# A change to a kernel

A Trainium2 kernel in raw Bass. Each change is traced through the code before it is run; then its result is given, and at the end why.

## The inputs

From the reference program:

~~~python
D_MODEL = 1024
BATCH = 1
SEQ = 1024
DEPTH = 1
CHUNK = 64
Q_BLOCK = 128
D_MIX = D_MODEL
GLA_WIDTH = D_MIX // 2
GLA_HEADS = 4
GLA_DV = GLA_WIDTH // GLA_HEADS
GLA_DK = GLA_DV // 2
GLA_LOWRANK = 16
GLA_TAU = 16.0
DIFF_WIDTH = D_MIX - GLA_WIDTH
DIFF_HEADS = 4
DIFF_DV = DIFF_WIDTH // DIFF_HEADS
DIFF_DQK = DIFF_DV // 2
ROPE_DIM = DIFF_DQK // 4
ROPE_THETA = 500000.0
MEM_LEN = 256
CROSS_HEADS = 4
CROSS_DH = D_MODEL // CROSS_HEADS
EPS = 1e-6
GLA_QK = GLA_HEADS * GLA_DK
DIFF_QK = DIFF_HEADS * 2 * DIFF_DQK
IN_SPLITS = (GLA_QK, GLA_QK, GLA_WIDTH, GLA_WIDTH, GLA_LOWRANK,
             DIFF_QK, DIFF_QK, DIFF_WIDTH, DIFF_WIDTH)
D_IN = 2 * GLA_QK + 2 * GLA_WIDTH + GLA_LOWRANK + 2 * DIFF_QK + 2 * DIFF_WIDTH
kernel_name = "hybrid_gla_diffattn_parallel_heads"
_drawn_inputs = setup_inputs
def setup_inputs(seed: int = 0) -> dict:
    key = jax.random.key(seed)
    ks = jax.random.split(key, 24)
    f32 = jnp.float32
    nrm = lambda k, shape, scale: jax.random.normal(k, shape, f32) * scale
    x = jax.random.normal(ks[0], (BATCH, SEQ, D_MODEL), f32)
    mem = jax.random.normal(ks[1], (BATCH, MEM_LEN, D_MODEL), f32)
    start = jax.random.randint(ks[2], (BATCH, 1), 0, 1024, dtype=jnp.int32)
    positions = (start + jnp.arange(SEQ, dtype=jnp.int32)[None, :]).astype(jnp.int32)
    return {
        "x": x,
        "mem": mem,
        "positions": positions,
        "norm_mix_w": 1.0 + nrm(ks[3], (DEPTH, D_MODEL), 0.02),
        "w_in": nrm(ks[4], (DEPTH, D_MODEL, D_IN), D_MODEL ** -0.5),
        "w_alpha2": nrm(ks[5], (DEPTH, GLA_LOWRANK, GLA_QK), GLA_LOWRANK ** -0.5),
        "b_alpha2": nrm(ks[6], (DEPTH, GLA_QK), 0.1),
        "gla_norm_w": 1.0 + nrm(ks[7], (DEPTH, GLA_DV), 0.02),
        "lam_q1": nrm(ks[8], (DEPTH, DIFF_DQK), 0.1),
        "lam_k1": nrm(ks[9], (DEPTH, DIFF_DQK), 0.1),
        "lam_q2": nrm(ks[10], (DEPTH, DIFF_DQK), 0.1),
        "lam_k2": nrm(ks[11], (DEPTH, DIFF_DQK), 0.1),
        "diff_norm_w": 1.0 + nrm(ks[12], (DEPTH, DIFF_DV), 0.02),
        "w_out": nrm(ks[13], (DEPTH, D_MIX, D_MODEL), D_MIX ** -0.5),
        "norm_cross_w": 1.0 + nrm(ks[14], (DEPTH, D_MODEL), 0.02),
        "norm_mem_w": 1.0 + nrm(ks[15], (DEPTH, D_MODEL), 0.02),
        "w_cq": nrm(ks[16], (DEPTH, D_MODEL, D_MODEL), D_MODEL ** -0.5),
        "w_ckv": nrm(ks[17], (DEPTH, D_MODEL, 2 * D_MODEL), D_MODEL ** -0.5),
        "w_co": nrm(ks[18], (DEPTH, D_MODEL, D_MODEL), D_MODEL ** -0.5),
        "final_norm_w": 1.0 + nrm(ks[19], (D_MODEL,), 0.02),
    }
def setup_inputs(seed=0):
    import zlib
    import numpy as np
    out = dict(_drawn_inputs(seed))
    spreads = {}
    factors = {'norm_mix_w': 3.011,
     'b_alpha2': 3.294,
     'gla_norm_w': 7.163,
     'lam_k1': 8.0,
     'lam_q2': 8.0,
     'diff_norm_w': 8.0,
     'norm_cross_w': 8.0,
     'norm_mem_w': 8.0,
     'final_norm_w': 2.838}
    for name, (base, spread) in spreads.items():
        noise = np.random.default_rng([zlib.crc32(name.encode()), seed]).standard_normal(out[name].shape)
        drawn = base * np.exp(spread * noise) if base else spread * noise
        out[name] = __import__('jax').numpy.asarray(drawn.astype(out[name].dtype))
    for name, factor in factors.items():
        out[name] = (out[name] * factor).astype(out[name].dtype)
    return out
~~~

## The kernel

This version passes the check below. Parts that the changes do not touch are left out, as marked.

~~~python
import math
from contextlib import ExitStack
import numpy as np
from concourse import mybir
F32 = mybir.dt.float32
F32R = mybir.dt.float32r
BF16 = mybir.dt.bfloat16
I32 = mybir.dt.int32
U32 = mybir.dt.uint32
ALU = mybir.AluOpType
ACT = mybir.ActivationFunctionType
AX = mybir.AxisListType
P = 128
S, D, M = 1024, 1024, 256
TT, KT, MT = S // P, D // P, M // P
EPS = 1e-6
CH = 64
GH, GDK, GDV, RANK = 4, 64, 128, 16
DH_N, DQK, DV = 4, 64, 128
XH, XD = 4, 256
ROPE, THETA = 16, 500000.0
LAM_INIT = 0.8 - 0.6 * math.exp(0.0)
NPAIR = GH // 2
NCH = S // CH
GLA_STEPS, DIFF_STEPS = NPAIR * TT, DH_N * TT
NEG = -1e30
C_GQ, C_GK, C_GV, C_GG, C_GA, C_DQ = 0, 256, 512, 1024, 1536, 1552
WC = 512
NW = 13
NRAW = 4
NSTAGE = 4
NV = 11
GROUPS = [("gqk",)] + [("gla", p) for p in range(NPAIR)] + [("diff", h) for h in range(DH_N)]
GROUPS += [("ck", 0), ("ck", 1), ("cv", 0), ("cv", 1), ("out", 0), ("out", 1)]
GROUPS += [("cq", 0), ("cq", 1), ("cq", 0), ("co", 0), ("co", 1), ("cq", 1), ("co", 0), ("co", 1)]
PROJ_SPLIT = [GLA_STEPS + n for n in (2, 3, 4, TT + 4, 2 * TT + 4)]
SIDE_BANK = [GLA_STEPS + n for n in (2, 4, TT + 4, 2 * TT + 4)]
def group_stages():
    use = [[("G0", n, k) for n in range(2) for k in range(KT)]]
    use += [[("proj", p * TT + t) for t in range(TT)] for p in range(NPAIR)]
    use += [[("proj", GLA_STEPS + h * TT + t) for t in range(TT)] for h in range(DH_N)]
    use += [[("K", 4 * g + c) for c in range(4)] for g in range(2)]
    use += [[("V", g, m) for m in range(MT)] for g in range(2)]
    use += [[("X", g, t) for t in range(TT)] for g in range(2)]
    asked = [[[("Q", half, 2 * g + c // 2, c % 2) for c in range(4)] for g in range(2)] for half in range(2)]
    mapped = [[[("C", half, g, t) for t in range(TT // 2)] for g in range(2)] for half in range(2)]
    return use + [*asked[0], asked[1][0], *mapped[0], asked[1][1], *mapped[1]]
def stages():
    def tr(t):
        return [("tr", t, 0), ("tr", t, 1)]
    def normed(t):
        return [("sq", t), ("scale", t)]
    def busy(part, n):
        return [("busy", part, n)]
    plan = [("zeros",), *normed(0), *normed(1), ("sq", 2), *busy(0, 24), ("tr", 0, 0), ("pos",), ("scale", 2), ("tr", 0, 1)]
    plan += [*busy(1, 2), ("tr", 1, 0), ("vec",), ("tr", 1, 1), *busy(2, 6), ("sq", 3), ("w", 0), ("tr", 2, 0), ("scale", 3)]
    plan += [("tr", 2, 1), *busy(3, 10), ("G0h", 0), ("w", 1), *tr(3), ("G0h", 1), ("w", 2), ("const",)]
    plan += [*normed(4), ("w", 3), *normed(5), ("ga", 0)]
    plan += [("G0", 0, 0), ("z", 0), *normed(6), ("w", 4), *normed(7), ("gate", 0), ("G0", 0, 1), *tr(4)]
    plan += [("w", 5), ("G0", 0, 2), *tr(5), ("w", 6), ("gsum", 0), ("G0", 0, 3), *tr(6), ("w", 7), ("G0", 0, 4), *tr(7)]
    plan += [("gexp", 0), ("G0", 0, 5), ("gdec", 0), ("w", 8), ("G0", 0, 6), ("w", 9), ("G0", 0, 7), ("w", 10)]
    plan += [("G0e", 0, c) for c in range(4)]
    plan += [("ga", 1), *normed(TT), ("w", 11), ("G0", 1, 0), ("z", 1), ("w", 12), ("ang",), ("gate", 1), ("G0", 1, 1)]
    plan += [*normed(TT + 1), ("G0", 1, 2), *tr(TT), ("w", 13), ("gsum", 1), ("G0", 1, 3), ("w", 14)]
    plan += [("G0", 1, 4), *tr(TT + 1), ("gexp", 1), ("w", 15), ("gdec", 1), ("G0", 1, 5), ("glaprep",), ("qk", 0)]
    plan += [("G0", 1, 6), ("kdT", 0), ("G0", 1, 7), ("sin",)] + [("G0e", 1, c) for c in range(4)]
    plan.extend([("rope",), ("proj", 0), ("gmul", 0)])
    for s in range(GLA_STEPS):
        plan.append(("scp", s))
        if s:
            plan.append(("ovar", s - 1))
        plan.extend([("sc", s), ("kv", s)])
        if s + 1 < GLA_STEPS:
            plan.extend([("qk", s + 1), ("kdT", s + 1)])
# ... lines 75 to 80 left out
    def turned_maps(i):
        return [("T", i, g) for g in range(i % TT // 4 + 1)]
    def turned_tile(n):
        more = [("loadm", (n + 2) % TT, (n + 2) // TT)] if n + 2 < 2 * TT else []
        return [("MT", n % TT, n // TT), *more]
    last = DIFF_STEPS - 1
# ... lines 87 to 134 left out
    def query(u, d):
        return ("Q", u // XH, u % XH, d)
    def split(u, d):
        return ("Qe", u // XH, u % XH, d)
    def head(kind, u):
        return (kind, u // XH, u % XH)
    def turned(u):
        return [(*head("PT", u), m) for m in range(MT)]
    def mixed_values(u):
        return [(*head("O", u), d) for d in range(2)]
    def attend(u):
        plan.extend([query(u + 1, 0), head("SC", u)] + (turned(u - 1) if u % XH else []))
        plan.extend([split(u + 1, 0), head("soft", u), query(u + 1, 1), split(u + 1, 1)])
        plan.extend(mixed_values(u - 1) if u % XH else [])
# ... lines 149 to 151 left out
    last = XH - 1
# ... lines 153 to 164 left out
    last = 2 * XH - 1
# ... lines 166 to 186 left out
        elif stage[0] in ("Q", "K"):
            n = place[(stage[0] + "e", *stage[1:])]
        return plan[n]
    after = {}
    for g in range(2, len(use)):
        before = use[g - 1]
# ... lines 193 to 217 left out
PLAN = with_weights(stages())
SEEN = {}
NTH = {}
# ... lines 221 to 223 left out
def at(kind, *which):
    return NTH[(kind, *which)]
def rings(kinds):
    out = {}
    for stage in PLAN:
        if stage[0] in kinds:
            out[stage] = len(out)
    return out
TQK_BANK = [1, 7] + [7 if i % TT < 4 else 1 for i in range(DIFF_STEPS - 2)]
TR = rings({"T", "MT", "HT", "PT"})
def ring_bank(stage):
    if stage[0] == "T":
        return 6 + stage[2]
    return 7 if stage[0] == "MT" and not stage[2] else 6 + TR[stage] % 2
RELOADS = [stage for stage in PLAN if stage[0] == "MT"]
RELOAD = {stage: n for n, stage in enumerate(RELOADS)}
PJ = rings({"K", "V", "X", "Q", "O", "C"})
PJ_BANKS = (0, 2, 3, 1)
GROUP_OF = {stage: g for g, use in enumerate(group_stages()) for stage in use}
FIRST_USE = {use[0] for use in group_stages()} | {("Ca", 1, 0, 0)}
LAST_USE = {use[-1] for use in group_stages()}
SPLIT = rings({"Ke", "V", "Qe", "O"})
# ... lines 246 to 256 left out
    before, held = {}, {}
# ... lines 258 to 264 left out
LATE_BANK, LATE_BEFORE = late_banks()
def own_signals(kinds):
    count, out = 0, {}
    for stage in PLAN:
        if stage[0] in kinds:
            count += stage not in LAST_USE
            out[stage] = count
    return out
PROJ_DONE = own_signals({"proj"})
LATE_DONE = own_signals({"K", "V", "X", "Q", "O", "C"})
def new_states(s):
    n = 2 * (s % TT) + 1
    return [n, n + 1] if n + 1 < NCH else [n]
def state_no(s, n):
    return s // TT * (NCH - 1) + n
def wait(eng, sem, value):
    if value > 0:
        eng.wait_ge(sem, value)
def build(nc, a, out):
    with ExitStack() as ctx:
        def sb(name, shape, dt=F32, stack=ctx):
            return stack.enter_context(nc.sbuf_tensor(name, shape, dt))
        def sem(name):
            return ctx.enter_context(nc.semaphore(name))
        bank0 = ctx.enter_context(nc.psum_tensor("bank0", [P, 512], F32))
        bank1 = ctx.enter_context(nc.psum_tensor("bank1", [P, 512], F32))
        wide = ctx.enter_context(nc.psum_tensor("banks2to5", [P, 4, 512], F32))
        last2 = ctx.enter_context(nc.psum_tensor("banks6to7", [P, 2, 512], F32))
        banks = [bank0[:, :], bank1[:, :]] + [wide[:, j, :] for j in range(4)] + [last2[:, j, :] for j in range(2)]
        actT_hi = sb("actT_hi", [P, KT, S], F32R)
        actT_lo = sb("actT_lo", [P, KT, S], F32R)
# ... lines 296 to 336 left out
        gate = sb("gate", [P, 512], F32, part1)
# ... lines 338 to 340 left out
        pv_f = sb("pv_f", [P, 2, P], F32, part1)
        zone_z = ExitStack()
        q_dec = sb("q_dec", [P, NPAIR, S], F32, zone_z)
        k_inv = sb("k_inv", [P, NPAIR, S], F32, zone_z)
        k_end = sb("k_end", [P, NPAIR, S], F32, zone_z)
        zone_z.close()
        qkT_hi = sb("qkT_hi", [P, 2, S], F32R, part1)
        qkT_lo = sb("qkT_lo", [P, 2, S], F32R, part1)
        prob = sb("prob", [P, 2, S], F32, part1)
        zone_a = ExitStack()
        stage_in = sb("stage_in", [P, NSTAGE, D], F32, zone_a)
        g_u = sb("g_u", [P, NPAIR, 512], F32, zone_a)
        g_l = sb("g_l", [P, NPAIR, 512], F32, zone_a)
        g_keep = sb("g_keep", [P, 512], F32, zone_a)
        ga_raw = sb("ga_raw", [P, KT, RANK], F32, zone_a)
        ga_both = sb("ga_both", [P, KT, 2 * RANK], F32R, zone_a)
        gaT = sb("gaT", [2 * RANK, 512], F32, zone_a)
        wa2 = sb("wa2", [2 * RANK, GH * GDK], F32, zone_a)
        vec_rows = sb("vec_rows", [28, P], F32, zone_a)
        pos_i = sb("pos_i", [TT, P], I32, zone_a)
        pos_rows = sb("pos_rows", [TT, P], F32, zone_a)
        zone_a.close()
        dv2 = sb("dv2", [P, NV, 2, P], F32R, part1)
        qk_tok = sb("qk_tok", [P, 2, 4, DQK], F32, part1)
        zone_b = ExitStack()
        q_hi = sb("q_hi", [P, 2, 4, CH], F32R, zone_b)
        q_lo = sb("q_lo", [P, 2, 4, CH], F32R, zone_b)
        k_hi = sb("k_hi", [P, 2, P], F32R, zone_b)
        k_lo = sb("k_lo", [P, 2, P], F32R, zone_b)
        ke_hi = sb("ke_hi", [P, 2, P], F32R, zone_b)
        ke_lo = sb("ke_lo", [P, 2, P], F32R, zone_b)
        v2 = sb("v2", [P, 2, 2, 256], F32R, zone_b)
        sc_f = sb("sc_f", [P, 2, P], F32, zone_b)
# ... lines 374 to 391 left out
        cq_hi = sb("cq_hi", [P, 2, 512], F32R)
        cq_lo = sb("cq_lo", [P, 2, 512], F32R)
        cpT_hi = sb("cpT_hi", [P, MT, 512], F32R)
        cpT_lo = sb("cpT_lo", [P, MT, 512], F32R)
        tile_b = sb("tile_b", [P, D])
        x_res = sb("x_res", [P, TT, D])
        cv_hi = sb("cv_hi", [P, MT, D], F32R)
        cv_lo = sb("cv_lo", [P, MT, D], F32R)
        sb("above_prT", [P, 256])
        ck_hi = sb("ck_hi", [P, KT, M], F32R)
        ck_lo = sb("ck_lo", [P, KT, M], F32R)
        tile_a = sb("tile_a", [P, D])
        mixed = nc.dram_tensor("mixed", (S, D), F32, kind="Internal").ap()
        d_vec = sem("vectors_loaded")
        d_ga = sem("gate_weights_loaded")
        d_lam = sem("lambda_vectors_loaded")
        pos_dve, vec_pe, vec_dve = sem("position_rows"), sem("vectors_turned"), sem("vectors_ready")
        d_stage = [sem(f"input_tile_loaded{j}") for j in range(NSTAGE)]
        d_raw = [sem(f"weight_loaded{j}") for j in range(NRAW)]
        d_mixg = [sem(f"gla_mix_stored{j}") for j in range(2)]
        d_mixd = [sem(f"diff_mix_stored{j}") for j in range(4)]
        d_tile = [sem(f"mixed_tile_loaded{j}") for j in range(2)]
        d_xres = [sem(f"residual_loaded{j}") for j in range(TT)]
        d_fw = sem("final_weights_loaded")
        d_out = sem("out_stored")
        pool_c = sem("pool_consts")
        dve_c = sem("dve_consts")
        act_c = sem("act_consts")
        dve_step = sem("dve_step")
        act_step = sem("act_step")
        sq_sum, var_ok, rs_ok, scaled = sem("in_squares"), sem("in_var"), sem("in_rsqrt"), sem("in_scaled")
        ga_pool = sem("gate_weights_split")
        tr_pe, tr_act, tr_dve = sem("inT_pe"), sem("inT_hi"), sem("inT_lo")
        w_act, w_dve, w_used = sem("w_hi_ready"), sem("w_lo_ready"), sem("w_used")
        ga_pe, ga_dve = sem("gaT_pe"), sem("gaT_copied")
# ... lines 427 to 449 left out
        w_in = a["w_in"][0].rearrange("(k p) n -> k p n", p=P)
# ... lines 451 to 472 left out
        def cols(t, n=1):
            return slice(t * P, (t + n) * P)
        def input_bank(t, kk):
            return banks[2 * (t % 2) + kk]
        def input_dest(t, kk):
            hi, lo, c = (actT_hi, actT_lo, cols(t)) if t < TT else (memT_hi, memT_lo, cols(t - TT))
            return hi[:, 4 * kk:4 * kk + 4, c], lo[:, 4 * kk:4 * kk + 4, c]
# ... lines 480 to 493 left out
        def query_keys(i):
            c = cols(i % TT)
            return qkT_hi[:, :, c], qkT_lo[:, :, c], banks[TQK_BANK[i]][:, 0:256].rearrange("p (j c) -> p j c", j=2)
        def late_job(stage):
            kind, *w = stage
            ps = banks[LATE_BANK[stage]]
            if kind == "K":
                return ck_hi[:, w[0], :], ck_lo[:, w[0], :], ps[:, 0:M], None
            if kind == "V":
                c = slice(WC * w[0], WC * w[0] + WC)
                return cv_hi[:, w[1], c], cv_lo[:, w[1], c], ps, None
            if kind == "Q":
                return cq_hi[:, w[2], :], cq_lo[:, w[2], :], ps, XD ** -0.5
            d = 2 * w[1] + w[2]
            return actT_hi[:, d, 512:1024], actT_lo[:, d, 512:1024], ps, None
        def proj_bank(s):
            return banks[5] if s in SIDE_BANK else bank0[:, :]
        def matmuls_done(stage):
            if stage in LAST_USE:
                return w_used, (GROUP_OF[stage] + 1) * KT
            if stage[0] == "proj":
                return pj_pe, PROJ_DONE[stage]
            return pr_pe, LATE_DONE[stage]
        block = ctx.enter_context(nc.Block())
        @block.sync
        def _(sp):
            def load_input(t):
                src = a["x"][0, cols(t), :] if t < TT else a["mem"][0, cols(t - TT), :]
                sp.dma_start(stage_in[:, t % NSTAGE, :], src).then_inc(d_stage[t % NSTAGE], 16)
            def load_weight(n):
                if n < len(GROUPS) * KT:
                    src, _ = weight_tile(n)
                    dst = w_raw[:, n % NRAW, :]
                    if len(src.shape) == 3:
                        dst = dst.rearrange("p (j c) -> p j c", j=src.shape[1])
                    sp.dma_start(dst, src).then_inc(d_raw[n % NRAW], 16)
            for t in range(3):
                load_input(t)
            for dst, src in (
                (vec_rows[0:8, :], a["norm_mix_w"][0].rearrange("(k p) -> k p", p=P)),
                (vec_rows[8:16, :], a["norm_cross_w"][0].rearrange("(k p) -> k p", p=P)),
                (vec_rows[16:24, :], a["norm_mem_w"][0].rearrange("(k p) -> k p", p=P)),
                (vec_rows[24:25, :], a["gla_norm_w"]),
                (vec_rows[25:26, :], a["diff_norm_w"]),
                (vec_rows[26:28, :], a["b_alpha2"][0].rearrange("(k p) -> k p", p=P)),
                (pos_i[:, :], a["positions"][0].rearrange("(t p) -> t p", p=P)),
            ):
                sp.dma_start(dst, src).then_inc(d_vec, 16)
            load_weight(0)
            load_input(3)
            load_weight(1)
            for dst, src in (
                (ga_raw[:, :, :], a["w_in"][0, :, C_GA:C_DQ].rearrange("(k p) r -> p k r", p=P)),
                (wa2[0:RANK, :], a["w_alpha2"][0]),
                (wa2[RANK:2 * RANK, :], a["w_alpha2"][0]),
            ):
                sp.dma_start(dst, src).then_inc(d_ga, 16)
            for n in range(2, NRAW):
                load_weight(n)
            for stage in PLAN:
                kind, *w = stage
                if kind == "tr" and w[1] == 1 and w[0] + NSTAGE < TT + MT:
                    sp.wait_ge(tr_pe, at("tr", w[0], 1))
                    load_input(w[0] + NSTAGE)
                elif kind == "w":
                    if w[0] + NRAW < len(GROUPS) * KT:
                        sp.wait_ge(w_dve, w[0] + 1)
                        load_weight(w[0] + NRAW)
                    if w[0] == 7:
                        for j, name in enumerate(("lam_q1", "lam_k1", "lam_q2", "lam_k2")):
                            sp.dma_start(lam_in[:, j, :], a[name].partition_broadcast(P)[:, 0, :]).then_inc(d_lam, 16)
                elif kind == "ofin":
                    s = w[0]
                    p, t = divmod(s, TT)
                    sp.wait_ge(of_dve, at("ofin", s))
                    sp.dma_start(mixed[cols(t), 256 * p:256 * p + 256],
                                 mix_out[:, 256 * (s % 2):256 * (s % 2) + 256]).then_inc(d_mixg[s % 2], 16)
                elif kind == "pvfin":
                    i = w[0]
                    h, t = divmod(i, TT)
                    sp.wait_ge(pf_dve, at("pvfin", i))
                    sp.dma_start(mixed[cols(t), GH * GDV + P * h:GH * GDV + P * h + P],
                                 mix_out[:, P * (i % 4):P * (i % 4) + P]).then_inc(d_mixd[i % 4], 16)
                elif kind == "loadm":
                    t, kk = w
                    n = RELOAD[("MT", t, kk)]
                    if n >= 2:
                        sp.wait_ge(ring_pe, TR[RELOADS[n - 2]] + 1)
                    if kk == 0:
                        for j in range(2):
                            sp.wait_ge(d_mixg[j], 16 * GLA_STEPS // 2)
                    else:
                        i = DIFF_STEPS - TT + t
                        sp.wait_ge(d_mixd[i % 4], 16 * (i // 4 + 1))
                    sp.dma_start(tile_a[:, 512 * (n % 2):512 * (n % 2) + 512],
                                 mixed[cols(t), 512 * kk:512 * kk + 512]).then_inc(d_tile[n % 2], 16)
                elif kind == "loadx":
                    if w[0] == 0:
                        sp.wait_ge(pf_dve, DIFF_STEPS)
                    sp.dma_start(x_res[:, w[0], :], a["x"][0, cols(w[0]), :]).then_inc(d_xres[w[0]], 16)
                elif kind == "loadw":
                    for j in range(4):
                        sp.wait_ge(d_mixd[j], 16 * DIFF_STEPS // 4)
                    sp.dma_start(tile_b[:, :], a["final_norm_w"].partition_broadcast(P)).then_inc(d_fw, 16)
                elif kind == "fin":
                    sp.wait_ge(fo_dve, at("fin", w[0]))
                    sp.dma_start(out[0, cols(w[0]), :], x_res[:, w[0], :]).then_inc(d_out, 16)
                elif kind == "end":
                    t = w[0]
                    sp.wait_ge(fo_dve, TT)
                    sp.dma_start(out[0, cols(t), 0:WC], x_res[:, t, 0:WC]).then_inc(d_out, 16)
                    sp.wait_ge(fo_act, 1)
                    sp.dma_start(out[0, cols(t), WC:D], tile_a[:, WC:D]).then_inc(d_out, 16)
            sp.wait_ge(d_out, 16 * (TT + 1))
        @block.gpsimd
        def _(pool):
            pool.memset(ident[:, :], 0.0).then_inc(pool_c, 1)
            pool.memset(gla_mask[:, :], 1.0).then_inc(pool_c, 1)
            pool.memset(neg_half[:, :], -0.5).then_inc(pool_c, 1)
            pool.wait_ge(pool_c, 3)
            pool.affine_select(out=ident[:, :], in_=ident[:, :], compare_op=ALU.not_equal, fill=1.0,
                               base=0, pattern=[[-1, P]], channel_multiplier=1).then_inc(pool_c, 1)
            pool.affine_select(out=gla_mask[:, :], in_=gla_mask[:, :], compare_op=ALU.is_ge, fill=0.0,
                               base=0, pattern=[[1, P]], channel_multiplier=-1).then_inc(pool_c, 1)
            pool.wait_ge(pool_c, 5)
            pool.memset(gla_mask[0:CH, CH:P], 0.0).then_inc(pool_c, 1)
            def rsqrt(dst, src, n, sem_in, value, sem_out):
                pool.wait_ge(sem_in, value)
                pool.tensor_tensor(dst, src, neg_half[:, 0:n], ALU.pow).then_inc(sem_out, 1)
            for stage in PLAN:
                kind, *w = stage
                if kind == "const":
                    pool.wait_ge(d_ga, 16 * 3)
                    pool.wait_ge(vec_dve, 1)
                    pool.tensor_tensor(ga_raw[:, :, :], ga_raw[:, :, :],
                                       nw_mix[:, :].unsqueeze(2).to_broadcast([P, KT, RANK]),
                                       ALU.mult).then_inc(ga_pool, 1)
                    pool.wait_ge(ga_pool, 1)
                    pool.tensor_copy(ga_both[:, :, 0:RANK], ga_raw[:, :, :]).then_inc(ga_pool, 1)
                    pool.wait_ge(ga_pool, 2)
                    pool.tensor_tensor(ga_both[:, :, RANK:2 * RANK], ga_raw[:, :, :],
                                       ga_both[:, :, 0:RANK].bitcast(F32), ALU.subtract).then_inc(ga_pool, 1)
                elif kind == "sq":
                    c = slice(w[0], w[0] + 1)
                    rsqrt(rs_in[:, c], var_in[:, c], 1, var_ok, at("sq", w[0]), rs_ok)
                elif kind == "o":
                    j = w[0] % 2
                    rsqrt(rs_o[:, j, :], var_o[:, j, :], 2, o_dve, at("o", w[0]), o_pool)
                elif kind == "PV":
                    j = w[0] % 2
                    rsqrt(rs_o[:, j, 0:1], var_o[:, j, 0:1], 1, pv_dve, at("PV", w[0]), pv_pool)
                elif kind == "nsq":
                    c = slice(w[0], w[0] + 1)
                    rsqrt(rs_x[:, c], var_x[:, c], 1, n_dve, at("nsq", w[0]), n_pool)
                elif kind == "fin":
                    c = slice(TT + w[0], TT + w[0] + 1)
                    rsqrt(rs_x[:, c], var_x[:, c], 1, f_dve, at("fin", w[0]), f_pool)
# ... lines 651 to 654 left out
        def _(act):
            steps = [0]
            def then_wait(ins):
                steps[0] += 1
                ins.then_inc(act_step, 1)
                act.wait_ge(act_step, steps[0])
            squared = []
            def square(src, total, sem_done, value):
                if squared:
                    act.wait_ge(*squared.pop())
                n = src.shape[-1]
                act.activation(junk[:, 0:n], src, ACT.Square, accum_out=total).then_inc(sem_done, 1)
                squared.append((sem_done, value))
            def copy(dst, src, scale=1.0):
                return act.activation(dst, src, ACT.Copy, scale=scale)
            for stage in PLAN:
# ... lines 671 to 695 left out
                elif kind == "gate":
# ... lines 697 to 703 left out
                    act.wait_ge(z_act, n + 1)
                    then_wait(act.activation(g_l[:, :, :], g_u[:, :, :], ACT.Abs))
                    then_wait(act.activation(g_l[:, :, :], g_l[:, :, :], ACT.Exp, scale=-1.0))
                    act.activation(g_l[:, :, :], g_l[:, :, :], ACT.Ln, bias=1.0).then_inc(ls_act, 1)
                elif kind == "gexp":
# ... lines 709 to 715 left out
                elif kind == "qk":
                    s = w[0]
                    p, t = divmod(s, TT)
                    if s == 0:
                        act.wait_ge(prep_dve, 1)
                        act.wait_ge(g0_dve, 4)
                        act.wait_ge(tr_pe, at("tr", TT + 1, 1))
                    if s >= 2:
                        act.wait_ge(o_pe, at("o", s - 2))
# ... lines 725 to 860 left out
        def _(dve):
            steps = [0]
            def then_wait(ins):
                steps[0] += 1
                ins.then_inc(dve_step, 1)
                dve.wait_ge(dve_step, steps[0])
            def lo_part(dst, src, hi, scale=None):
                if scale is None:
                    return dve.tensor_tensor(dst, src, hi.bitcast(F32), ALU.subtract)
                return dve.scalar_tensor_tensor(dst, src, scale, hi.bitcast(F32), ALU.mult, ALU.subtract)
            for stage in PLAN:
                kind, *w = stage
                if kind == "zeros":
                    dve.memset(row_pick[:, :], 0.0)
                    dve.memset(row_neg[:, :], 0.0)
                    then_wait(dve.memset(g_keep[:, :], 1.0))
                    for r in (0, DQK):
                        dve.memset(row_pick[r:r + 1, 0:CH], 1.0)
                        dve.memset(row_neg[r:r + 1, :], NEG)
                    then_wait(dve.memset(g_keep[:, :].rearrange("p (j c) -> p j c", c=CH)[:, :, 0], 0.0))
                elif kind == "pos":
                    dve.wait_ge(d_vec, 16 * 7)
                    dve.tensor_copy(pos_rows[:, :], pos_i[:, :]).then_inc(pos_dve, 1)
                elif kind == "vec":
                    dve.wait_ge(vec_pe, 1)
                    then_wait(dve.tensor_copy(vecs[:, :], banks[5][:, 0:28]))
                    dve.tensor_copy(pos_f[:, :], banks[5][:, 28:36]).then_inc(vec_dve, 1)
                elif kind == "ang":
                    dve.wait_ge(d_lam, 16 * 4)
                    then_wait(dve.tensor_tensor(lam_pr[:, :, :], lam_in[:, 0:4:2, :], lam_in[:, 1:4:2, :], ALU.mult))
                    dve.tensor_reduce(lam_s[:, 0:2], lam_pr[:, :, :], AX.X, ALU.add).then_inc(dve_c, 1)
                    dve.wait_ge(vec_dve, 1)
                    inv = (THETA ** (-np.arange(0, ROPE, 2, dtype=np.float32) / ROPE)).astype(np.float32)
                    for j in range(ROPE // 2):
                        last = dve.tensor_scalar(ang[:, :, j], pos_f[:, :], float(inv[j]), None, ALU.mult)
                    then_wait(last)
                    then_wait(dve.tensor_scalar(ang_k[:, :, :], ang[:, :, :], 1.0 / (2 * math.pi), None, ALU.mult))
                    then_wait(dve.tensor_copy(ang_f[:, :, :], ang_k[:, :, :]))
                    turn1 = 6.28125
                    turn2 = round((2 * math.pi - turn1) * 2 ** 17) / 2 ** 17
                    turn3 = 2 * math.pi - turn1 - turn2
                    for part in (turn1, turn2, turn3):
                        then_wait(dve.scalar_tensor_tensor(ang[:, :, :], ang_f[:, :, :], -part, ang[:, :, :],
                                                           ALU.mult, ALU.add))
                    dve.tensor_scalar(ang2[:, 0, :, :], ang[:, :, :], math.pi / 2, None, ALU.add)
                    then_wait(dve.tensor_copy(ang2[:, 1, :, :], ang[:, :, :]))
                    for op, by in ((ALU.is_gt, math.pi), (ALU.is_lt, -math.pi)):
                        then_wait(dve.tensor_scalar(ang_w[:, :, :, :], ang2[:, :, :, :], by, None, op))
                        then_wait(dve.scalar_tensor_tensor(ang2[:, :, :, :], ang_w[:, :, :, :], -2 * by,
                                                           ang2[:, :, :, :], ALU.mult, ALU.add))
                    dve.tensor_scalar(ang2[:, :, :, :], ang2[:, :, :, :], 3.1415925, -3.1415925,
                                      ALU.min, ALU.max).then_inc(dve_c, 1)
                elif kind == "rope":
# ... lines 914 to 922 left out
                    dve.wait_ge(act_c, 2)
                    then_wait(dve.scalar_tensor_tensor(neg_lam[:, :], lam_s[:, 3:4], -LAM_INIT, lam_s[:, 2:3],
                                                       ALU.add, ALU.subtract))
                elif kind == "sq":
# ... lines 927 to 932 left out
                    dve.wait_ge(rs_ok, at("sq", t))
                    dve.tensor_scalar(stage_in[:, t % NSTAGE, :], stage_in[:, t % NSTAGE, :], rs_in[:, t:t + 1], None,
                                      ALU.mult).then_inc(scaled, 1)
                elif kind == "tr":
                    hi, lo = input_dest(*w)
                    dve.wait_ge(tr_act, at(*stage))
                    lo_part(lo, input_bank(*w).rearrange("p (j c) -> p j c", j=4), hi).then_inc(tr_dve, 1)
                elif kind == "w":
                    n = w[0]
                    dve.wait_ge(w_act, n + 1)
                    _, scale = weight_tile(n)
                    lo_part(w_lo[:, n % NW, :], w_raw[:, n % NRAW, :], w_hi[:, n % NW, :],
                            scale).then_inc(w_dve, 1)
                elif kind == "ga":
                    dve.wait_ge(ga_pe, at(*stage))
                    dve.tensor_copy(gaT[:, :], banks[3][0:2 * RANK, :]).then_inc(ga_dve, 1)
                elif kind == "gsum":
                    n = w[0]
                    dve.wait_ge(ls_act, n + 1)
                    then_wait(dve.scalar_tensor_tensor(g_u[:, :, :], g_u[:, :, :], 0.0, g_l[:, :, :],
                                                       ALU.min, ALU.subtract))
                    for p in range(NPAIR):
                        last = dve.tensor_tensor_scan(g_l[:, p, :], g_keep[:, :], g_u[:, p, :], 0.0,
                                                      ALU.mult, ALU.add)
                    last.then_inc(gG_dve, 1)
                    dve.wait_ge(gG_dve, n + 1)
                    G = g_l[:, :, :].rearrange("p a (j c) -> p (a j) c", c=CH)
                    dve.tensor_tensor(g_u[:, :, :].rearrange("p a (j c) -> p (a j) c", c=CH),
                                      G[:, :, CH - 1:CH].to_broadcast([P, NCH, CH]), G,
                                      ALU.subtract).then_inc(gD_dve, 1)
                elif kind == "gdec":
                    n = w[0]
# ... lines 965 to 984 left out
                elif kind == "glaprep":
                    dve.wait_ge(pool_c, 6)
                    dve.wait_ge(tr_pe, at("tr", TT + 1, 1))
                    dve.wait_ge(tr_act, at("tr", TT + 1, 1))
                    dve.wait_ge(z_pe, 2)
                    dve.wait_ge(ga_pe, 2)
# ... lines 991 to 994 left out
                elif kind == "qk":
# ... lines 996 to 998 left out
                    lo_part(q_lo[:, s % 2, 0:4:3, :], q_dec[:, p, cols(t)].rearrange("p (j c) -> p j c", j=2),
                            q_hi[:, s % 2, 0:4:3, :])
                    lo_part(k_lo[:, s % 2, :], k_inv[:, p, cols(t)], k_hi[:, s % 2, :]).then_inc(qk_dve, 1)
                elif kind == "kdT":
                    s = w[0]
                    dve.wait_ge(kd_act, s + 1)
                    lo_part(ke_lo[:, s % 2, :], bank1[:, 0:P], ke_hi[:, s % 2, :]).then_inc(kd_dve, 1)
                elif kind == "proj" and w[0] < GLA_STEPS:
                    s = w[0]
                    dve.wait_ge(pj_act, s + 1)
                    lo_part(v2[:, s % 2, 1, :], bank0[:, 0:256], v2[:, s % 2, 0, :]).then_inc(v_dve, 1)
                elif kind == "gmul":
                    s = w[0]
# ... lines 1012 to 1021 left out
                elif kind == "sc":
                    s = w[0]
                    dve.wait_ge(sc_act, s + 1)
                    lo_part(sc_lo[:, :, :], sc_f[:, :, :], sc_hi[:, :, :]).then_inc(sc_dve, 1)
                elif kind == "kv":
                    s = w[0]
# ... lines 1028 to 1039 left out
                    for n in new_states(s):
                        dve.wait_ge(st_act, state_no(s, n))
                        lo_part(st2[:, n % 4, 1, :], state[:, n % 2, :], st2[:, n % 4, 0, :]).then_inc(stl_dve, 1)
                elif kind == "o":
                    s = w[0]
# ... lines 1045 to 1063 left out
                elif kind == "proj":
# ... lines 1065 to 1082 left out
                    dve.tensor_tensor(rot_s[:, :, h:ROPE], ps[:, :, 0:h], sn[:, :, h:ROPE], ALU.mult)
                    then_wait(dve.tensor_tensor(rot_c[:, :, :], ps[:, :, 0:ROPE], cs, ALU.mult))
                    dve.tensor_tensor(rot, rot_c[:, :, :], rot_s[:, :, :], ALU.add).then_inc(pj_dve, 1)
                elif kind == "TQK":
                    hi, lo, ps = query_keys(w[0])
                    dve.wait_ge(tq_act, w[0] + 1)
                    lo_part(lo, ps, hi).then_inc(tq_dve, 1)
                elif kind in ("T", "MT", "HT", "PT"):
                    hi, lo, ps = ring_job(stage)
                    dve.wait_ge(ring_act, TR[stage] + 1)
                    lo_part(lo, ps, hi).then_inc(ring_dve, 1)
                elif kind == "max":
                    i = w[0]
                    n = P * (i % TT + 1)
                    dve.wait_ge(s_pe, i + 1)
                    both = wide[:, :, :].rearrange("p (m j) c -> p m (j c)", m=2)[:, :, 0:n]
                    then_wait(dve.tensor_reduce(neg_max[:, i % 2, :], both, AX.X, ALU.max, negate=True))
                    dve.tensor_scalar(neg_maxs[:, i % 2, :], neg_max[:, i % 2, :], DQK ** -0.5, None,
                                      ALU.mult).then_inc(s_max, 1)
                elif kind == "comb":
# ... lines 1103 to 1107 left out
                    dve.scalar_tensor_tensor(eps_sum[:, j:j + 1], exp_sum[:, j, 0:1], EPS, exp_sum[:, j, 0:1],
                                             ALU.mult, ALU.mult)
                    then_wait(dve.scalar_tensor_tensor(map_ratio[:, :], inv_sum[:, :], exp_sum[:, j, 0:1],
                                                       neg_lam[:, :], ALU.mult, ALU.mult))
                    dve.scalar_tensor_tensor(prob[:, 0, 0:n], prob[:, 1, 0:n], map_ratio[:, :],
# ... lines 1113 to 1134 left out
                elif kind in ("Ke", "V", "Qe", "O"):
                    job = (kind[0], *w) if kind in ("Ke", "Qe") else stage
                    hi, lo, ps, scale = late_job(job)
                    dve.wait_ge(pr_act, SPLIT[stage] + 1)
                    lo_part(lo, ps, hi, scale).then_inc(pr_dve, 1)
                elif kind in ("X", "C"):
                    g, t = w[-2], w[-1] + (4 * w[0] if kind == "C" else 0)
# ... lines 1142 to 1152 left out
                elif kind == "SC":
                    dve.wait_ge(x_pe, at(*stage))
                    four = wide[:, 2:4, :].rearrange("p j (i c) -> p (j i) c", c=M)
                    then_wait(dve.tensor_reduce(x_negmax[:, :], four, AX.X, ALU.max, negate=True))
                    rs = rs_x[:, 4 * w[0]:4 * w[0] + 4]
                    dve.wait_ge(n_pool, at("nsq", 4 * w[0] + 3))
                    dve.tensor_tensor(x_negmaxs[:, :], x_negmax[:, :], rs, ALU.mult).then_inc(x_max, 1)
                elif kind == "soft":
                    dve.wait_ge(x_act, at(*stage))
                    then_wait(dve.reciprocal(x_inv[:, :], x_sum[:, :]))
                    pr = tile_a[:, :].rearrange("p (j c) -> p j c", c=M)
                    dve.tensor_tensor(pr, pr, x_inv[:, :].unsqueeze(2).to_broadcast([P, 4, M]),
# ... lines 1165 to 1195 left out
        def _(pe):
            def mm3(dst, l_hi, l_lo, r_hi, r_lo, start, stop):
                pe.matmul(dst, l_hi, r_hi, start=start, stop=False)
                pe.matmul(dst, l_hi, r_lo, start=False, stop=False)
                return pe.matmul(dst, l_lo, r_hi, start=False, stop=stop)
            def project(stage, dst, stationary, moving, first=0, end=KT):
                g = GROUP_OF[("C", *stage[1:]) if stage[0] == "Ca" else stage]
                for k in range(first, end):
# ... lines 1204 to 1213 left out
            def signal(ins, stage, sem_done):
                if stage not in LAST_USE:
                    ins.then_inc(sem_done, 1)
            def weights(c, n=P):
                return lambda k, slot: (w_hi[:, slot, c:c + n], w_lo[:, slot, c:c + n])
            def activations(c):
                return lambda k, slot: (actT_hi[:, k, c], actT_lo[:, k, c])
            def memory_tokens(c):
                return lambda k, slot: (memT_hi[:, k, c], memT_lo[:, k, c])
            def late_bank(stage):
                if LATE_BEFORE[stage] is not None:
                    pe.wait_ge(pr_dve, PJ[LATE_BEFORE[stage]] + 1)
                return banks[LATE_BANK[stage]]
# ... lines 1227 to 1239 left out
            for stage in PLAN:
# ... lines 1241 to 1249 left out
                    pe.transpose(banks[5][:, 0:28], vec_rows[:, :], ident[0:28, 0:28])
                    pe.transpose(banks[5][:, 28:36], pos_rows[:, :], ident[0:TT, 0:TT]).then_inc(vec_pe, 1)
                elif kind == "tr":
                    t, kk = w
                    pe.wait_ge(scaled, at("scale", t))
                    wait(pe, tr_dve, at(*stage) - 4)
                    if t % 2 and t > 3:
                        pe.wait_ge(z_act, 1 + (t > TT))
                    for j in range(4):
                        last = pe.transpose(input_bank(t, kk)[:, cols(j)], stage_in[:, t % NSTAGE, cols(4 * kk + j)],
                                            ident[:, :])
                    last.then_inc(tr_pe, 1)
                elif kind == "ga":
                    n = w[0]
                    pe.wait_ge(ga_pool, 3)
                    pe.wait_ge(d_ga, 16 * 3)
                    pe.wait_ge(tr_dve, at("tr", 4 * n + 3, 1))
                    wait(pe, z_act, n)
                    c = slice(512 * n, 512 * n + 512)
                    for k in range(KT):
                        pe.matmul(banks[3][0:2 * RANK, :], ga_both[:, k, :], actT_hi[:, k, c],
                                  start=k == 0, stop=False)
                        last = pe.matmul(banks[3][0:2 * RANK, :], ga_both[:, k, :], actT_lo[:, k, c],
                                         start=False, stop=k == KT - 1)
                    last.then_inc(ga_pe, 1)
                elif kind == "z":
                    n = w[0]
                    pe.wait_ge(ga_dve, n + 1)
                    for p in range(NPAIR):
                        last = pe.matmul(banks[2 + p], wa2[:, cols(p)], gaT[:, :], start=True, stop=True)
                    last.then_inc(z_pe, 1)
                elif kind == "G0h":
                    k = w[0]
                    if k == 0:
                        pe.wait_ge(tr_dve, at("tr", 1, 1))
                        pe.wait_ge(vec_dve, 1)
                    pe.wait_ge(w_dve, k + 1)
                    for c in range(4):
                        mm3(banks[4 + c][:, 0:256], w_hi[:, k, cols(c)], w_lo[:, k, cols(c)],
                            actT_hi[:, k, 0:256], actT_lo[:, k, 0:256], k == 0, False)
                elif kind == "G0":
                    n, k = w
                    half = ("G0h", k) in NTH and n == 0
                    t = slice(512 * n + 256 * half, 512 * n + 512)
                    if k == 0:
                        pe.wait_ge(tr_dve, at("tr", 4 * n + 3, 1))
                    if n == 0:
                        pe.wait_ge(w_dve, k + 1)
# ... lines 1298 to 1306 left out
                elif kind == "kdT":
                    s = w[0]
                    p, t = divmod(s, TT)
                    if s == 0:
                        pe.wait_ge(g0_dve, 4)
                        pe.wait_ge(tr_dve, at("tr", TT, 1))
                    wait(pe, kd_dve, s)
                    pe.transpose(bank1[:, 0:P], k_end[:, p, cols(t)], ident[:, :]).then_inc(kd_pe, 1)
                elif kind == "proj":
# ... lines 1316 to 1318 left out
                    if s == 0:
                        pe.wait_ge(tr_dve, at("tr", TT + 1, 1))
                    last = project(stage, proj_bank(s), activations(cols(s % TT)),
                                   lambda k, slot: (w_hi[:, slot, :], w_lo[:, slot, :]),
# ... lines 1323 to 1515 left out
                    def outputs(k, slot):
                        if kind == "Ca" and k == 0:
                            pe.wait_ge(pr_dve, PJ[("O", half, 1, 1)] + 1)
                        if kind == "C" and k % 2 == 0:
                            pe.wait_ge(pr_dve, PJ[("O", half, k // 2, 1)] + 1)
                        return actT_hi[:, k, 512 + P * t:640 + P * t], actT_lo[:, k, 512 + P * t:640 + P * t]
# ... lines 1522 to 1528 left out
NAMES = ["x", "mem", "positions", "norm_mix_w", "w_in", "w_alpha2", "b_alpha2", "gla_norm_w", "lam_q1", "lam_k1",
         "lam_q2", "lam_k2", "diff_norm_w", "w_out", "norm_cross_w", "norm_mem_w", "w_cq", "w_ckv", "w_co",
         "final_norm_w"]
def kernel(**inputs):
# ... lines 1533 to 1536 left out
    for name in NAMES:
        array = np.ascontiguousarray(inputs[name])
        arrays[f"in_{name}"] = array
        args[name] = nc.dram_tensor(f"in_{name}", array.shape, mybir.dt.from_np(array.dtype),
                                    kind="ExternalInput").ap()
    out = nc.dram_tensor("out", (1, S, D), F32, kind="ExternalOutput").ap()
# ... lines 1543 to 1546 left out
~~~

## The check

Each version is built for the chip and then run in the instruction-level simulator with its race detector on. The run must end, and the outputs must be finite and agree with the reference within bounds. A version can fail by a data race, a semaphore race, a deadlock, NaN or inf, wrong values, a read of memory that it has not written, or a refusal by the build. The simulator fills memory that was never written with NaN and refuses most reads of bytes that still belong to an earlier tile.

## Change 1, to the kernel above

~~~diff
--- before.py
+++ after.py
@@ -55,8 +55,8 @@
     plan = [("zeros",), *normed(0), *normed(1), ("sq", 2), *busy(0, 24), ("tr", 0, 0), ("pos",), ("scale", 2), ("tr", 0, 1)]
     plan += [*busy(1, 2), ("tr", 1, 0), ("vec",), ("tr", 1, 1), *busy(2, 6), ("sq", 3), ("w", 0), ("tr", 2, 0), ("scale", 3)]
     plan += [("tr", 2, 1), *busy(3, 10), ("G0h", 0), ("w", 1), *tr(3), ("G0h", 1), ("w", 2), ("const",)]
-    plan += [*normed(4), ("w", 3), *normed(5), ("ga", 0)]
-    plan += [("G0", 0, 0), ("z", 0), *normed(6), ("w", 4), *normed(7), ("gate", 0), ("G0", 0, 1), *tr(4)]
+    plan += [*normed(4), ("w", 3), *normed(5), ("const2",), ("ga", 0)]
+    plan += [("G0", 0, 0), *normed(6), ("G0", 0, 1), ("z", 0), ("w", 4), *normed(7), ("gate", 0), *tr(4)]
     plan += [("w", 5), ("G0", 0, 2), *tr(5), ("w", 6), ("gsum", 0), ("G0", 0, 3), *tr(6), ("w", 7), ("G0", 0, 4), *tr(7)]
     plan += [("gexp", 0), ("G0", 0, 5), ("gdec", 0), ("w", 8), ("G0", 0, 6), ("w", 9), ("G0", 0, 7), ("w", 10)]
     plan += [("G0e", 0, c) for c in range(4)]
@@ -353,9 +353,10 @@
         g_l = sb("g_l", [P, NPAIR, 512], F32, zone_a)
         g_keep = sb("g_keep", [P, 512], F32, zone_a)
         ga_raw = sb("ga_raw", [P, KT, RANK], F32, zone_a)
-        ga_both = sb("ga_both", [P, KT, 2 * RANK], F32R, zone_a)
-        gaT = sb("gaT", [2 * RANK, 512], F32, zone_a)
-        wa2 = sb("wa2", [2 * RANK, GH * GDK], F32, zone_a)
+        ga_both = sb("ga_both", [P, KT, 3, 2 * RANK], F32R, zone_a)
+        gaT = sb("gaT", [6 * RANK, 512], F32R, zone_a)
+        wa2 = sb("wa2", [6 * RANK, GH * GDK], F32, zone_a)
+        wa2_parts = sb("wa2_parts", [6 * RANK, GH * GDK], F32R, zone_a)
         vec_rows = sb("vec_rows", [28, P], F32, zone_a)
         pos_i = sb("pos_i", [TT, P], I32, zone_a)
         pos_rows = sb("pos_rows", [TT, P], F32, zone_a)
@@ -404,6 +405,7 @@
         mixed = nc.dram_tensor("mixed", (S, D), F32, kind="Internal").ap()
         d_vec = sem("vectors_loaded")
         d_ga = sem("gate_weights_loaded")
+        d_wa2 = sem("gate_second_weights_loaded")
         d_lam = sem("lambda_vectors_loaded")
         pos_dve, vec_pe, vec_dve = sem("position_rows"), sem("vectors_turned"), sem("vectors_ready")
         d_stage = [sem(f"input_tile_loaded{j}") for j in range(NSTAGE)]
@@ -542,14 +544,12 @@
             load_weight(0)
             load_input(3)
             load_weight(1)
-            for dst, src in (
-                (ga_raw[:, :, :], a["w_in"][0, :, C_GA:C_DQ].rearrange("(k p) r -> p k r", p=P)),
-                (wa2[0:RANK, :], a["w_alpha2"][0]),
-                (wa2[RANK:2 * RANK, :], a["w_alpha2"][0]),
-            ):
-                sp.dma_start(dst, src).then_inc(d_ga, 16)
+            sp.dma_start(ga_raw[:, :, :],
+                         a["w_in"][0, :, C_GA:C_DQ].rearrange("(k p) r -> p k r", p=P)).then_inc(d_ga, 16)
             for n in range(2, NRAW):
                 load_weight(n)
+            for r in range(0, 6 * RANK, RANK):
+                sp.dma_start(wa2[r:r + RANK, :], a["w_alpha2"][0]).then_inc(d_wa2, 16)
             for stage in PLAN:
                 kind, *w = stage
                 if kind == "tr" and w[1] == 1 and w[0] + NSTAGE < TT + MT:
@@ -623,16 +623,26 @@
             for stage in PLAN:
                 kind, *w = stage
                 if kind == "const":
-                    pool.wait_ge(d_ga, 16 * 3)
+                    pool.wait_ge(d_ga, 16)
                     pool.wait_ge(vec_dve, 1)
                     pool.tensor_tensor(ga_raw[:, :, :], ga_raw[:, :, :],
                                        nw_mix[:, :].unsqueeze(2).to_broadcast([P, KT, RANK]),
                                        ALU.mult).then_inc(ga_pool, 1)
                     pool.wait_ge(ga_pool, 1)
-                    pool.tensor_copy(ga_both[:, :, 0:RANK], ga_raw[:, :, :]).then_inc(ga_pool, 1)
+                    thrice = ga_raw[:, :, :].unsqueeze(2).to_broadcast([P, KT, 3, RANK])
+                    pool.tensor_copy(ga_both[:, :, :, 0:RANK], thrice).then_inc(ga_pool, 1)
                     pool.wait_ge(ga_pool, 2)
-                    pool.tensor_tensor(ga_both[:, :, RANK:2 * RANK], ga_raw[:, :, :],
-                                       ga_both[:, :, 0:RANK].bitcast(F32), ALU.subtract).then_inc(ga_pool, 1)
+                    pool.tensor_tensor(ga_both[:, :, :, RANK:2 * RANK], thrice,
+                                       ga_both[:, :, :, 0:RANK].bitcast(F32), ALU.subtract).then_inc(ga_pool, 1)
+                elif kind == "const2":
+                    pool.wait_ge(ga_pool, 3)
+                    pool.wait_ge(d_wa2, 16 * 6)
+                    pool.tensor_copy(wa2_parts[:, :], wa2[:, :]).then_inc(ga_pool, 1)
+                    pool.wait_ge(ga_pool, 4)
+                    low = slice(4 * RANK, 6 * RANK)
+                    pool.tensor_tensor(wa2_parts[low, :], wa2[low, :], wa2_parts[low, :].bitcast(F32),
+                                       ALU.subtract).then_inc(ga_pool, 1)
+                    pool.wait_ge(ga_pool, 5)
                 elif kind == "sq":
                     c = slice(w[0], w[0] + 1)
                     rsqrt(rs_in[:, c], var_in[:, c], 1, var_ok, at("sq", w[0]), rs_ok)
@@ -945,7 +955,9 @@
                             scale).then_inc(w_dve, 1)
                 elif kind == "ga":
                     dve.wait_ge(ga_pe, at(*stage))
-                    dve.tensor_copy(gaT[:, :], banks[3][0:2 * RANK, :]).then_inc(ga_dve, 1)
+                    then_wait(dve.tensor_copy(gaT[:, :], banks[3][0:6 * RANK, :]))
+                    low = slice(2 * RANK, 4 * RANK)
+                    lo_part(gaT[low, :], banks[3][low, :], gaT[low, :]).then_inc(ga_dve, 1)
                 elif kind == "gsum":
                     n = w[0]
                     dve.wait_ge(ls_act, n + 1)
@@ -1262,21 +1274,21 @@
                 elif kind == "ga":
                     n = w[0]
                     pe.wait_ge(ga_pool, 3)
-                    pe.wait_ge(d_ga, 16 * 3)
                     pe.wait_ge(tr_dve, at("tr", 4 * n + 3, 1))
                     wait(pe, z_act, n)
                     c = slice(512 * n, 512 * n + 512)
                     for k in range(KT):
-                        pe.matmul(banks[3][0:2 * RANK, :], ga_both[:, k, :], actT_hi[:, k, c],
-                                  start=k == 0, stop=False)
-                        last = pe.matmul(banks[3][0:2 * RANK, :], ga_both[:, k, :], actT_lo[:, k, c],
+                        both = ga_both[:, k, :, :].rearrange("p a r -> p (a r)")
+                        pe.matmul(banks[3][0:6 * RANK, :], both, actT_hi[:, k, c], start=k == 0, stop=False)
+                        last = pe.matmul(banks[3][0:6 * RANK, :], both, actT_lo[:, k, c],
                                          start=False, stop=k == KT - 1)
                     last.then_inc(ga_pe, 1)
                 elif kind == "z":
                     n = w[0]
                     pe.wait_ge(ga_dve, n + 1)
+                    pe.wait_ge(ga_pool, 5)
                     for p in range(NPAIR):
-                        last = pe.matmul(banks[2 + p], wa2[:, cols(p)], gaT[:, :], start=True, stop=True)
+                        last = pe.matmul(banks[2 + p], wa2_parts[:, cols(p)], gaT[:, :], start=True, stop=True)
                     last.then_inc(z_pe, 1)
                 elif kind == "G0h":
                     k = w[0]
~~~

### Trace

1. The diff, hunk by hunk.
- `stages()`: adds `("const2",)` before `("ga", 0)`; moves `("z", 0)` and `("w", 4)` behind `("G0", 0, 1)`.
- Buffers in zone_a: `ga_both` becomes [128, 8, 3, 32], `gaT` [96, 512] in F32R, `wa2` [96, 256], and `wa2_parts` [96, 256] F32R is new.
- Semaphore `d_wa2` is new.
- sync: one load on `d_ga`; six loads of `w_alpha2` on `d_wa2`, after the raw weight loads.
- gpsimd: `const` writes three copies of hi and lo columns; `const2` splits `wa2`; `ga_pool` now ends at 5.
- vector `ga`: a copy of bank 3 rows 0-95, then a `lo_part` on rows 32-63.
- tensor: `ga` makes 96 output rows; `z` waits on `ga_pool` 5 and multiplies `wa2_parts` by `gaT`.

2. Plan order: does moving `z` close a cycle? On the tensor queue the order is ga 0, G0(0,0), G0(0,1), z 0, tr 4. G0(0,1) needs `w_dve` 2, which comes from ("w", 1), well before. z 0 needs `ga_dve` 1 and `ga_pool` 5. The vector engine signals `ga_dve` on reaching ga 0, which needs only `ga_pe` 1. `const2` needs DMAs only. The gate stage on the scalar engine still follows z 0 in the plan, and tr 5 still waits with `pe.wait_ge(z_act, 1 + (t > TT))` before touching banks 2 and 3. The scales of tiles 6 and 7 need loads released by tr 2 and tr 3, both already issued. No cycle appears in the printed waits. `with_weights` is partly left out, so its placement of later weights is not traced.

3. Does the order inside the G0 accumulation change? It runs G0h 0, G0h 1, G0(0,0), G0(0,1), G0(0,2), as before. z writes banks 2 and 3, while the printed G0h output is in banks 4 to 7; the start flags of z clear other banks' bits only, since the Trainium skill's PSUM page confines the clear to the output's bank and quadrants. The remaining G0 lines are left out.

4. Loads. The six targets are rows 0, 16, 32, 48, 64 and 80, each 16 rows, so all 96 rows of `wa2` are written. `pool.wait_ge(d_wa2, 16 * 6)` asks for 96, the total of all six; no partial value is used, so completion order among the DMAs does not matter. The issue has no wait in front of it. `d_ga` now totals 16 and the pool waits for 16. The removed `pe.wait_ge(d_ga, 16 * 3)` covered `ga_raw` and `wa2`; PE no longer reads `wa2`, and `ga_both` is covered by `ga_pool` 3. No other printed line waits on `d_ga`.

5. Pool `const`. `thrice` is `ga_raw` viewed as [128, 8, 3, 16] with a zero step on dim 2. The output `ga_both[:, :, :, 0:RANK]` has the same shape: partition plus three free dims, all in SBUF, with a step of zero only on the input. `ga_pool` goes 1, 2, 3, each waited before the next dependent operation. Copy a holds hi in columns 32a..32a+15 and lo in 32a+16..32a+31.

6. Pool `const2`. It first waits for 3, already met. `tensor_copy` writes F32R hi into all 96 rows and raises 4. The subtract runs on rows 64-95 after `pool.wait_ge(ga_pool, 4)`, reads `wa2_parts[low, :]` and overwrites it elementwise at equal addresses, then raises 5. Rows 0-63 hold hi; rows 64-95 hold lo. Is a wait on `ga_pool` ambiguous now? All increments come from one chain, each ordered by a wait on the previous value, so 3 and 5 each have one meaning.

7. Tensor `ga`. `both` is 96 contiguous columns of one k: 8 slices k = 0..7, stride 96 elements. The output `banks[3][0:6 * RANK, :]` is 96 rows by 512 fp32, one bank and three quadrants. Start at k=0 on the hi product clears those quadrants; the lo product and k=1..7 accumulate; stop comes at k=7. For n=0 the bank's previous user is tr 3, closed by `tr_dve` at (3,1); for n=1 the wait is `z_act` 1 and `tr_dve` at (7,1).

8. Vector `ga`. The copy writes `gaT` rows 0-95 with hi values, and `then_wait` holds for completion. The Trainium skill's VectorE page says a same-engine read after write is unsafe without a semaphore; here `dve_step` supplies one. Then rows 32-63 become bank minus hi. All three operands start at partition 32, with one PSUM input and one SBUF input, so the two-PSUM-input rule and the quadrant rule are both kept. `ga_dve` rises on this second operation, which completes after the first, so z cannot overwrite bank 3 early.

9. For n=1, does the copy overwrite `gaT` under z 0? The vector engine waits for `ga_pe` 2; ga 1 sits behind z 0 on the tensor queue and has itself waited for `z_act` 1, which follows the first gate stage's use of z 0. The printed chain reaches back to z 0, though the scalar lines before `z_act` are left out; matmuls also complete in program order.

10. Arithmetic of z. Contraction is over 96 rows: 0-31 hi·hi, 32-63 lo·hi, 64-95 hi·lo. Inside each 32, the 16 rows from the hi columns and the 16 from the lo columns meet identical copies of `w_alpha2`, and sum to the full low-rank activation. This is the three-product form of `mm3`; the omitted lo·lo term is second order. Both operands are F32R, each written by a copy or subtract into an F32R tile. Output is [128, 512] per bank, two banks.

11. Space and aliasing. zone_a per partition was 16384 + 4096 + 4096 + 2048 + 512 + 1024 + 2048 + 1024 + 3·512 = 32768 bytes; it becomes 35840, up 3072. The overlay printed after it totals 26624 bytes up to the end of `sc_f`, with more tiles in left-out lines, such as `sc_hi`, `sc_lo`, `state` and `st2`. With `st2` at four slots of two 256-wide parts (8192 bytes) alone it reaches 34816, so the larger of the two zones cannot be formed exactly.

12. Could an overlay tile overwrite the shifted buffers too early? Overlay bytes up to 26624 face `stage_in`, `g_u`, `g_l` and `g_keep` at unchanged offsets. The moved ones are `gaT`, `wa2`, `vec_rows`, `pos_i`, `pos_rows`, plus the grown `ga_both` and new `wa2_parts`. `glaprep` waits for `z_pe` 2 and `ga_pe` 2. z has waited for `ga_pool` 5, so `z_pe` 2 covers the last reads of `gaT`, `wa2_parts`, `wa2` and `ga_raw`; `ga_pe` 2 covers `ga_both`. `vec_rows` and the position rows ended before `vec_pe` 1. The scalar engine's qk waits for `prep_dve`. A left-out tile between offsets 32768 and 35840 written before `glaprep` would be the only exposure, and no printed line shows one.

13. Forecast: no fault follows from the printed lines. The riskiest new access is the in-place `lo_part` on `gaT[low, :]`, closed by `then_wait` before it and by `ga_dve` on it; next is the changed zone overlap, closed where printed by `dve.wait_ge(z_pe, 2)`. Unseen overlay lines leave some doubt. The version is expected to pass.

Verdict before the run: it passes the check (chance of passing: 83 in 100).

### Result

The version passed the check. It also gave the right result on a Trainium2 chip.

## Why change 1 passed

A near version failed with a data race:

~~~text
RaceCondition: Serialization hazard (Pool instruction with Q7 core 0 reading SBUF partitions 64-79 then Pool instruction with Q7 core 4 reading SBUF partitions 64-79): the earlier instruction is Pool instruction #20 and engine Pool is only synchronized with Pool instructions through #19 when the current instruction issues; two Q7 cores both reading, or both writing, the same 16 SBUF partitions at the same time can corrupt data and hang the Pool engine (seen on trn2 hardware). Make the Pool engine wait for the earlier instruction's completion before it issues the current one.
Earlier instruction:
[cut]
~~~

From that version to this one:

~~~diff
--- before.py
+++ after.py
@@ -56,5 +56,5 @@
     plan += [*busy(1, 2), ("tr", 1, 0), ("vec",), ("tr", 1, 1), *busy(2, 6), ("sq", 3), ("w", 0), ("tr", 2, 0), ("scale", 3)]
     plan += [("tr", 2, 1), *busy(3, 10), ("G0h", 0), ("w", 1), *tr(3), ("G0h", 1), ("w", 2), ("const",)]
-    plan += [*normed(4), ("w", 3), *normed(5), ("ga", 0)]
+    plan += [*normed(4), ("w", 3), *normed(5), ("const2",), ("ga", 0)]
     plan += [("G0", 0, 0), *normed(6), ("G0", 0, 1), ("z", 0), ("w", 4), *normed(7), ("gate", 0), *tr(4)]
     plan += [("w", 5), ("G0", 0, 2), *tr(5), ("w", 6), ("gsum", 0), ("G0", 0, 3), *tr(6), ("w", 7), ("G0", 0, 4), *tr(7)]
@@ -635,4 +635,6 @@
                     pool.tensor_tensor(ga_both[:, :, :, RANK:2 * RANK], thrice,
                                        ga_both[:, :, :, 0:RANK].bitcast(F32), ALU.subtract).then_inc(ga_pool, 1)
+                elif kind == "const2":
+                    pool.wait_ge(ga_pool, 3)
                     pool.wait_ge(d_wa2, 16 * 6)
                     pool.tensor_copy(wa2_parts[:, :], wa2[:, :]).then_inc(ga_pool, 1)
@@ -641,4 +643,5 @@
                     pool.tensor_tensor(wa2_parts[low, :], wa2[low, :], wa2_parts[low, :].bitcast(F32),
                                        ALU.subtract).then_inc(ga_pool, 1)
+                    pool.wait_ge(ga_pool, 5)
                 elif kind == "sq":
                     c = slice(w[0], w[0] + 1)
~~~

The easiest place to break is the Pool subtract on `low = slice(4 * RANK, 6 * RANK)`, whose operands start at partition 64. Q7 cores are counted from the operand's start partition, so its core 0 serves partitions 64-79. In a Pool instruction starting at 0, those partitions belong to core 4. The message states the rule: two cores must not both read, or both write, the same 16 partitions at once, so Pool must wait for the first instruction's completion.

Both borders are closed. Before the subtract, `pool.wait_ge(ga_pool, 4)` holds it until the `wa2_parts` copy, which starts at 0, is complete. After it, `pool.wait_ge(ga_pool, 5)` holds the next Pool instruction until the subtract is complete.

The near version has the same subtract inside `const` without the trailing wait. Its message, core 0 then core 4 on 64-79, fits the subtract followed by a start-0 instruction, likely the `rsqrt` of the next `sq` stage. That one waits on `var_ok`, which says nothing about the subtract's completion. The added `pool.wait_ge(ga_pool, 3)` separates instructions that all start at 0, so it does not answer this message. A version with only the trailing wait added: not run.

The trace in hindsight. The forecast was right, but not through the real risk. Step 6 checked the subtract's data and the meaning of `ga_pool`, never which core serves partitions 64-79; step 13 named `gaT` as riskiest instead.

Step 2 is false: "`const2` needs DMAs only"; it also needs `pool.wait_ge(ga_pool, 3)`, so the `const` chain and `vec_dve`. Step 6 gives no ground for "already met"; no printed line before `const2` waits for 3.

The byte sums 32768, 35840 and 26624 recount correctly. Steps 2, 3, 9, 11 and 12 rest partly on left-out lines, step 11 also on an assumed `st2` width. Step 12 is false in "the only exposure": by the trace's own byte counts, offsets 31232 to 32768 held `vec_rows` and the position rows, dead early, and now hold parts of `gaT` and `wa2`, so a left-out tile written there before `glaprep` would be exposed too. The pass settles the doubt about the zone overlap for the simulator's run, and the chip's right result supports it there.

To carry over. When a change adds a Pool compute instruction whose operands start at a partition other than 0, check that a wait or an explicit drain on Pool separates it, both before it and after it, from every other Pool instruction that starts elsewhere where both read, or both write, the same partitions.
